# Four of the large input loads moved from the SP queue to the GpSimd queue, with a queue reset on GpSimd, in a hand-synchronised ReLU-and-row-sum kernel

A Trainium2 kernel in Tile, reviewed for correctness before it was run.

## The reference

~~~python
import numpy as np
def setup_inputs():
    batch, seq, dim = 32, 512, 1024
    return {
        "x": np.random.randn(batch, seq, dim).astype(np.float32),
    }
def reference(x: np.ndarray) -> np.ndarray:
    relu_x = np.maximum(x, 0)
    return np.sum(relu_x, axis=-1).astype(np.float32)
import numpy as _np_drawn
_drawn = setup_inputs
def setup_inputs():
    _np_drawn.random.seed(223192317)
    return _drawn()
~~~

## The kernel before

This version passed the check below.

~~~python
import concourse.bass as bass
import concourse.tile as tile
from concourse import mybir
F32 = mybir.dt.float32
RELU = mybir.ActivationFunctionType.Relu
MAX, ADD = mybir.AluOpType.max, mybir.AluOpType.add
P = 128
ROWS = 16
NBUF = 3
TWO = [[16], [16], [16], [8, 8], [8, 8], [7, 7], []]
ACT = [0, 0, 0, 0, 0, 2, 9]
DVE = [0, 0, 0, 0, 0, 0, 7]
TAIL = [8, 4]
START_PIECE, END_PIECE = 280, 260
PIECES = [240, 244]
EARLY = 1
def kernel_body(tc: tile.TileContext, x: bass.AP, out: bass.AP):
    nc = tc.nc
    sems = Semaphores(tc)
    tc.close()
    tc.compile()
    nc.cur_bb = nc.bb_map[tc.start_bb_name]
    body = nc.cur_bb.bb.instructions
    ends = list(body)
    body.clear()
    n_stores = relu_sum(nc, sems, x, out)
    body.extend(ends)
    nc.cur_bb = nc.bb_map[tc.start_bb_name + "_end"]
    nc.cur_bb.bb.instructions.clear()
    nums = sorted(s.num for s in (*sems.loads, sems.act, sems.dve))
    cleared = range(nums[0], nums[-1] + 1)
    assert len(cleared) == len(nums)
    nc.sync.sem_clear(cleared)
    nc.sync.wait_ge(sems.stored, 16 * n_stores).then_inc(sems.stored, -16 * n_stores)
    open_without_barrier(tc, EARLY)
class Semaphores:
    def __init__(self, tc: tile.TileContext):
        n = len(TWO) + len(TAIL) + 2 + len(PIECES)
        self.loads = [tc.alloc_semaphore(f"load{i}") for i in range(n)]
        self.act = tc.alloc_semaphore("act")
        self.dve = tc.alloc_semaphore("dve")
        self.stored = tc.alloc_semaphore("stored")
def relu_sum(nc, sems: Semaphores, x: bass.AP, out: bass.AP):
    x_flat = x.flatten_outer_dims()
    N, D = x_flat.shape
    NT = N // P
    NB = len(TWO)
    assert N == P * NT == P * ROWS * (NB + 1)
    assert sum(TAIL) == ROWS - 4 and START_PIECE + END_PIECE + sum(PIECES) == D
    bufs = [nc.alloc_sbuf_tensor(f"io{i}", [P, ROWS, D], F32) for i in range(NBUF)]
    res = nc.alloc_sbuf_tensor("res", [P, NT], F32)
    extra = len(PIECES) + 1
    parts = [
        nc.alloc_sbuf_tensor(f"piece{i}", [P, w + extra * (i + 1 == len(PIECES))], F32)
        for i, w in enumerate(PIECES)
    ]
    N1 = P * ROWS
    xf = x_flat[:N1].rearrange("(p m) d -> p m d", p=P)
    xv = x_flat[N1:].rearrange("(p m) d -> p m d", p=P)
    o_flat = out.rearrange("b s -> (b s)")
    of = o_flat[:N1].rearrange("(p m) -> p m", p=P)
    ov = o_flat[N1:].rearrange("(p m) -> p m", p=P)
    def rows(m, n):
        if m < ROWS:
            return xf[:, m : m + n, :]
        return xv[:, m - ROWS : m - ROWS + n, :]
    def sums(m, n):
        if m < ROWS:
            return of[:, m : m + n], res[:, m : m + n]
        return ov[:, m - ROWS : m - ROWS + n], res[:, m : m + n]
    n_load = n_act = n_dve = n_store = 0
    def load(dst, src, after=None):
        nonlocal n_load
        dma = nc.sync.dma_start(out=dst, in_=src)
        if after:
            dma.wait_op(sems.dve, after[1], "sem-ge")
        dma.then_inc(sems.loads[n_load], 16)
        n_load += 1
        return sems.loads[n_load - 1]
    def store(m, n, act, dve):
        nonlocal n_store
        dst, src = sums(m, n)
        nc.sync.wait_ge(sems.act, act)
        nc.sync.dma_start(out=dst, in_=src).wait_op(sems.dve, dve, "sem-ge").then_inc(
            sems.stored, 16
        )
        n_store += 1
    def clamp(ap, loaded):
        nonlocal n_act
        if n_act == 0:
            nc.scalar.preload_act_table(RELU).wait_op(loaded, 16, "sem-ge")
            loaded = None
        i = nc.scalar.activation(out=ap, in_=ap, func=RELU)
        if loaded is not None:
            i.wait_op(loaded, 16, "sem-ge")
        i.then_inc(sems.act, 1)
        n_act += 1
    def total(ap, m, n):
        nonlocal n_dve
        nc.vector.tensor_reduce(
            out=res[:, m : m + n], in_=ap, axis=mybir.AxisListType.X, op=ADD
        ).wait_op(sems.act, n_act, "sem-ge").then_inc(sems.dve, 1)
        n_dve += 1
    def act_row(ap, accum_out, loaded):
        nonlocal n_act
        i = nc.scalar.activation(out=ap, in_=ap, func=RELU, accum_out=accum_out)
        if loaded is not None:
            i.wait_op(loaded, 16, "sem-ge")
        i.then_inc(sems.act, 1)
        n_act += 1
    def dve_row(ap, accum_out, loaded):
        nonlocal n_dve
        i = nc.vector.tensor_scalar(
            out=ap,
            in0=ap,
            scalar1=0.0,
            scalar2=None,
            op0=MAX,
            op1=ADD,
            accum_out=accum_out,
        )
        if loaded is not None:
            i.wait_op(loaded, 16, "sem-ge")
        i.then_inc(sems.dve, 1)
        n_dve += 1
    freed = []
    m = 0
    for j in range(NB):
        buf = bufs[j % NBUF]
        loaded = load(buf[:, :, :], rows(m, ROWS), j >= NBUF and freed[j - NBUF])
        c = 0
        act_waits = dve_waits = loaded
        for n in TWO[j]:
            clamp(buf[:, c : c + n, :], act_waits)
            total(buf[:, c : c + n, :], m + c, n)
            act_waits = None
            c += n
        for _ in range(ACT[j]):
            act_row(buf[:, c, :], res[:, m + c : m + c + 1], act_waits)
            act_waits = None
            c += 1
        for _ in range(DVE[j]):
            dve_row(buf[:, c, :], res[:, m + c : m + c + 1], dve_waits)
            dve_waits = None
            c += 1
        assert c == ROWS
        freed.append((n_act, n_dve))
        m += ROWS
    buf = bufs[NB % NBUF]
    c = 0
    for n in TAIL:
        loaded = load(
            buf[:, c : c + n, :], rows(m, n), None if c else freed[NB - NBUF]
        )
        for i in range(n):
            if i % 2 == 0 or (n == 8 and i == 7):
                act_row(buf[:, c, :], res[:, m : m + 1], loaded if i == 0 else None)
            else:
                dve_row(buf[:, c, :], res[:, m : m + 1], loaded if i == 1 else None)
            c += 1
            m += 1
    flat = buf[:, :, :].rearrange("p c d -> p (c d)")
    src = rows(m, 4).rearrange("p c d -> p (c d)")
    at = c * D
    split = 2 * D
    b = split + START_PIECE
    end = split + D - END_PIECE
    last, w = parts[-1], PIECES[-1]
    others = [last[:, w + i : w + i + 1] for i in range(extra)]
    loaded = load(flat[:, at : at + b], src[:, :b])
    act_row(buf[:, c, :], res[:, m : m + 1], loaded)
    sums_act = n_act
    dve_row(buf[:, c + 1, :], res[:, m + 1 : m + 2], loaded)
    sums_dve = n_dve
    dve_row(flat[:, at + split : at + b], others[0], None)
    loaded = load(flat[:, at + end : at + 4 * D], src[:, end:])
    act_row(buf[:, c + 3, :], res[:, m + 3 : m + 4], loaded)
    dve_row(flat[:, at + end : at + 3 * D], others[1], loaded)
    arrived = []
    for part, n in zip(parts, PIECES):
        arrived.append(load(part[:, :n], src[:, b : b + n]))
        b += n
    assert b == end
    store(0, ROWS, *freed[0])
    store(ROWS, NT - ROWS - 2, sums_act, sums_dve)
    for i in range(len(PIECES) - 1):
        dve_row(parts[i][:, :], others[2 + i], arrived[i])
    nc.vector.wait_ge(arrived[-1], 16)
    nc.vector.tensor_scalar(
        out=last[:, :],
        in0=last[:, :],
        scalar1=0.0,
        scalar2=None,
        op0=MAX,
        op1=ADD,
        accum_out=res[:, NT - 2 : NT - 1],
    ).wait_op(sems.dve, n_dve, "sem-ge").then_inc(sems.dve, 1)
    n_dve += 1
    store(NT - 2, 2, n_act, n_dve)
    return n_store
def open_without_barrier(tc: tile.TileContext, n_loads: int):
    SP = mybir.EngineType.SP
    blocks = tc.nc.main_func.blocks
    opening = blocks[0].instructions
    body = next(b for b in blocks if b.name == tc.start_bb_name).instructions
    for i in list(opening):
        if isinstance(i, (mybir.InstDrain, mybir.InstEventSemaphore)):
            opening.remove(i)
    loads = [i for i in body if i.engine == SP][:n_loads]
    for i in loads:
        assert isinstance(i, mybir.InstDMACopy)
        body.remove(i)
    at = next(n for n, i in enumerate(opening) if i.engine == SP)
    opening[at:at] = loads
_INS = ['x']
_OUTS = [((32, 512), 'float32')]
def kernel(**inputs):
    import numpy as _np
    import concourse.bacc as _bacc
    import concourse.tile as _tile
    from concourse import mybir as _mybir
    from concourse.bass_utils import run_bass_kernel_spmd as _run
    nc = _bacc.Bacc("TRN2", target_bir_lowering=False, num_devices=1)
    arrays, args = {}, []
    for name in _INS:
        a = _np.ascontiguousarray(inputs[name])
        if a.dtype.kind in "iu":
            a = a.astype(_np.int64)
        arrays[f"in_{name}_dram"] = a
        args.append(nc.dram_tensor(f"in_{name}_dram", a.shape, _mybir.dt.from_np(a.dtype), kind="ExternalInput").ap())
    for i, (shape, dtype) in enumerate(_OUTS):
        dt = _mybir.dt.from_np(_np.dtype(dtype))
        args.append(nc.dram_tensor(f"out_{i}_dram", shape, dt, kind="ExternalOutput").ap())
    with _tile.TileContext(nc) as tc:
        kernel_body(tc, *args)
    r = _run(nc, [arrays], core_ids=[0])
    got = tuple(r.results[0][f"out_{i}_dram"] for i in range(len(_OUTS)))
    return got[0]
~~~

## The change

The kernel streams 128-partition blocks of x through three 64 KiB-per-partition buffers, and ScalarE and VectorE clamp and sum the rows. This version issues loads 2 to 5 from GpSimd as single-packet transfers, so that software-generated descriptors carry the middle of the stream while SP keeps the opening, the tail and the stores. Each moved load keeps its completion semaphore and its buffer-reuse wait. Once the consumers of block 5 are done, GpSimd waits for the four loads and resets its DMA state for their semaphores, so the kernel can be run again.

~~~diff
--- before.py
+++ after.py
@@ -13,8 +13,9 @@
 TAIL = [8, 4]
 START_PIECE, END_PIECE = 280, 260
 PIECES = [240, 244]
 EARLY = 1
+SOFT = (2, 3, 4, 5)
 def kernel_body(tc: tile.TileContext, x: bass.AP, out: bass.AP):
     nc = tc.nc
     sems = Semaphores(tc)
     tc.close()
@@ -70,9 +71,12 @@
         return ov[:, m - ROWS : m - ROWS + n], res[:, m : m + n]
     n_load = n_act = n_dve = n_store = 0
     def load(dst, src, after=None):
         nonlocal n_load
-        dma = nc.sync.dma_start(out=dst, in_=src)
+        if n_load in SOFT:
+            dma = nc.gpsimd.dma_start(out=dst, in_=src, single_packet=True)
+        else:
+            dma = nc.sync.dma_start(out=dst, in_=src)
         if after:
             dma.wait_op(sems.dve, after[1], "sem-ge")
         dma.then_inc(sems.loads[n_load], 16)
         n_load += 1
@@ -145,8 +149,14 @@
             c += 1
         assert c == ROWS
         freed.append((n_act, n_dve))
         m += ROWS
+    nc.gpsimd.wait_ge(sems.act, freed[SOFT[-1]][0])
+    nc.gpsimd.wait_ge(sems.dve, freed[SOFT[-1]][1])
+    for j in SOFT:
+        nc.gpsimd.wait_ge(sems.loads[j], 16)
+    first = sems.loads[SOFT[0]].num
+    nc.gpsimd.dma_reset(range(first, first + len(SOFT)))
     buf = bufs[NB % NBUF]
     c = 0
     for n in TAIL:
         loaded = load(
~~~

## The check

The check is the build for the chip, then a run in the instruction-level simulator with its race detector on. The run must end, and the outputs must be finite and agree with the reference within bounds. The ways it can end:

A. it passes
B. a data race: two accesses to the same memory (SBUF, PSUM or DRAM) that nothing orders, a PSUM bank conflict among them
C. a semaphore race: a wait that different increments can meet, or an increment or clear that is not ordered with a wait and can change what the wait sees
D. deadlock or hang: instructions wait on each other for ever, whether the build finds the cycle, the simulator stops, or the run times out
E. NaN or inf turns up in an output or on the way
F. wrong values: finite, but they differ from the reference by more than the check allows
G. a read of memory that was never written or still holds another tile's data, or an access out of bounds
H. the build refuses the kernel: no space, an operand or instruction that the hardware rules do not allow, or a check of the builder such as low-precision accumulation
I. the chip stops the program with an error

## The review, before the run

**Buffer reuse.** The counts in `freed` are (1,1), (2,2), (3,3), (5,5), (7,7), (11,9), (20,16). Load 2 fills a fresh buffer and has no wait. Loads 3, 4 and 5 wait on GpSimd for dve ≥ 1, 2 and 3. Load 6 on SP waits for 5 and the first tail load for 7. Each value is reached only after the `total` that reads the old block. Blocks 0 to 4 have no `act_row`, so the DVE count alone covers them. Splitting the loads over two queues loses nothing, because these waits never relied on queue order. Safe.

**Load completion.** Each load has its own semaphore, raised by 16. `n_load` is 2 to 5 exactly for blocks 2 to 5, so `SOFT` selects the intended ones. The first `clamp` of each of these blocks waits for 16. VectorE reaches their data through `sems.act`. Safe.

**Early load.** `open_without_barrier` moves the first SP instruction, which is still load 0. Safe.

**Deadlock.** GpSimd issues loads 2 to 5, then waits for act ≥ 11 and dve ≥ 9. Blocks 0 to 5 alone reach those values, and they need only loads 0 to 5. There is no cycle.

**`dma_reset` against the consumers.** Only ScalarE waits directly on loads 2 to 5, because `DVE[j]` is 0 there. Each of those waits comes before an act increment at or below 11. `nc.gpsimd.wait_ge(sems.act, freed[SOFT[-1]][0])` therefore orders the reset after them. The range `first` to `first + 4` is right if semaphore numbers ascend; the existing assert proves contiguity, not direction.

**Build.** Data and dtypes are unchanged with no cast, so a GpSimd DMA is legal. SBUF use does not grow. Each DMA moves 64 KiB per partition, and `single_packet=True` on it is a small build risk: if a descriptor is one 4 KiB row, an engine gets 128, above the 64-descriptor packet limit in the Trainium skill (DMA: Bandwidth & Descriptors). If the contiguous rows merge, it is about 8.

**The final clear, the least trusted place.** SP runs `nc.sync.sem_clear(cleared)` over all 13 load semaphores, `act` and `dve`. The end block's barrier is gone (`nc.cur_bb.bb.instructions.clear()`), so every other engine's wait on these semaphores must reach SP through some later increment.

For ScalarE and VectorE it does. Each of their waits precedes an increment of act or dve, and the last `store` waits for the totals, act ≥ 29 and dve ≥ 26.

The GpSimd waits carried by the load DMAs are covered too: load 5 completes only after they pass, and ScalarE's count depends on load 5.

The six new standalone waits are not covered: `wait_ge(sems.act, 11)`, `wait_ge(sems.dve, 9)` and the four `wait_ge(sems.loads[j], 16)`. After them GpSimd executes only `dma_reset`. It increments nothing, and SP waits on nothing that GpSimd does after issuing load 5.

SP can thus legally clear `act`, `dve` and the loads while GpSimd still sits in front of one of those waits. The wait would then never be met. `dma_reset` and the clear of the same four semaphores are unordered as well.

In simulated time GpSimd should pass these waits well before the tail ends, so a real hang or wrong sums are unlikely. A detector that works from ordering rather than timing should report a clear not ordered with a wait. An increment on GpSimd after the reset, waited on by SP before `sem_clear`, would close it.

**Numerics.** The arithmetic is unchanged.

Chances: A 25%, B 3%, C 59%, D 4%, E 1%, F 1%, G 1%, H 5%, I 1%.

Forecast: C

## The result

The version failed with a semaphore race.

~~~text
SemaphoreRace: SP (I-168) clears semaphore 102:load2 from 16 to 0 and is not ordered after Pool (I-133)'s wait for it >= 16, which this update can make false again: on hardware the wait may pass before that, after it, or never.
~~~

## The repair

A later version passed the same check. Against the failing version:

~~~diff
--- before.py
+++ after.py
@@ -28,16 +28,22 @@
     body.extend(ends)
     nc.cur_bb = nc.bb_map[tc.start_bb_name + "_end"]
     nc.cur_bb.bb.instructions.clear()
-    nums = sorted(s.num for s in (*sems.loads, sems.act, sems.dve))
-    cleared = range(nums[0], nums[-1] + 1)
-    assert len(cleared) == len(nums)
-    nc.sync.sem_clear(cleared)
+    nc.sync.wait_ge(sems.pool, 1)
+    nc.sync.sem_clear(span(sems.act, sems.dve, sems.pool, *sems.hard))
     nc.sync.wait_ge(sems.stored, 16 * n_stores).then_inc(sems.stored, -16 * n_stores)
     open_without_barrier(tc, EARLY)
+def span(*sems):
+    nums = sorted(s.num for s in sems)
+    assert nums[-1] - nums[0] + 1 == len(nums)
+    return range(nums[0], nums[-1] + 1)
 class Semaphores:
     def __init__(self, tc: tile.TileContext):
         n = len(TWO) + len(TAIL) + 2 + len(PIECES)
-        self.loads = [tc.alloc_semaphore(f"load{i}") for i in range(n)]
+        self.soft = [tc.alloc_semaphore(f"load{i}") for i in SOFT]
+        self.hard = [tc.alloc_semaphore(f"load{i}") for i in range(n) if i not in SOFT]
+        soft, hard = iter(self.soft), iter(self.hard)
+        self.loads = [next(soft if i in SOFT else hard) for i in range(n)]
+        self.pool = tc.alloc_semaphore("pool")
         self.act = tc.alloc_semaphore("act")
         self.dve = tc.alloc_semaphore("dve")
         self.stored = tc.alloc_semaphore("stored")
@@ -154,8 +160,9 @@
     nc.gpsimd.wait_ge(sems.dve, freed[SOFT[-1]][1])
     for j in SOFT:
         nc.gpsimd.wait_ge(sems.loads[j], 16)
-    first = sems.loads[SOFT[0]].num
-    nc.gpsimd.dma_reset(range(first, first + len(SOFT)))
+    nc.gpsimd.dma_reset(span(*sems.soft))
+    nc.gpsimd.sem_clear(span(*sems.soft))
+    nc.gpsimd.sem_inc(sems.pool, 1)
     buf = bufs[NB % NBUF]
     c = 0
     for n in TAIL:
~~~

## Which parts matter

Each of these was run through the same check:

- only the part of the repair at lines 40 to 40 (from `self.loads = [tc.alloc_semaphore(f"load{i}") for i in range(n)]`) of the failing version: was refused by the build ("AssertionError:  /   line 249, in kernel: kernel_body(tc, *args) /   line 33, in kernel_body: assert len(cleared) == len(nums)")
- the repair without its part at lines 157 to 158 (from `first = sems.loads[SOFT[0]].num`) of the failing version: deadlocked ("DeadlockException: Deadlock detected! / simulate(): machine quiescent with 1 timeline(s) still parked — deadlock: /   core 0 I-169: parked on SemWait { wait: SyncWait { sync_type: semaphore, id: 113, ant_name: Some("pool"), wait_mode: sem_ge_imm, wait_value: Some(1), wait_reg: None }, receive_overhead_ns: 0 }")

## Why

**The fault.** The change adds six standalone waits on GpSimd: `nc.gpsimd.wait_ge(sems.act, freed[SOFT[-1]][0])` (11), its `sems.dve` twin (9), and `nc.gpsimd.wait_ge(sems.loads[j], 16)` for j = 2 to 5. It leaves the old line `nc.sync.sem_clear(cleared)`, which zeroes all 13 load semaphores, `act` and `dve` from SP.

Before that clear, SP's last ordering point is `store(NT - 2, 2, n_act, n_dve)`, with act ≥ 29 and dve ≥ 26. Those counts come only from ScalarE and VectorE. They show that load 5 was issued and had landed, because ScalarE's clamp of block 5 waits for it. They show nothing about what GpSimd did after issuing load 5. GpSimd then performs the six waits and `dma_reset`, and increments nothing. The end block's barrier has been removed (`nc.cur_bb.bb.instructions.clear()`).

So no chain leads from GpSimd's wait for load2 ≥ 16 to SP's clear, and the clear makes that condition false again. That is the message: load2 goes from 16 to 0, "not ordered after Pool (I-133)'s wait for it >= 16".

The message names load2. With 13 loads starting at 100 (load2 is 102), `act` and `dve` would be 113 and 114. The checker may simply have met load2 first, while loads 3 to 5, `act` and `dve` have the same gap. That is inferred from the code.

**The repair.** GpSimd runs `nc.gpsimd.sem_inc(sems.pool, 1)` after its six waits, and SP runs `nc.sync.wait_ge(sems.pool, 1)` before its clear. That pair orders the `act` and `dve` clear after GpSimd's waits.

The soft load semaphores leave SP's range. `nc.gpsimd.sem_clear(span(*sems.soft))` clears them on the engine that waited for them. ScalarE's waits on them are also behind it: they precede act increments no later than the eleventh, and GpSimd has waited for 11. This is a real ordering, not a silenced check.

Grouping `soft` and `hard` in the allocation makes each of the two cleared ranges contiguous, which `span` asserts.

**The part runs.** The allocation part alone was refused. `pool` then sits between the loads and `act`, so the range holds 16 numbers against 15 in the list. That run says nothing about the race.

Without the GpSimd lines, the run deadlocked. In code order the missing increment belongs in `relu_sum`, after the reset; the waiter, SP's `wait_ge(sems.pool, 1)`, comes after `relu_sum` returns. Nothing ever raises `pool`. The two halves of the handshake are needed together: by the code, an increment that SP does not wait for would not order SP's clear (not run).

**Not settled.** No run shows whether moving the soft clear to GpSimd is needed. A smaller repair might keep one SP clear, with `pool` added to its list, plus the handshake (not run). Load2 was still 16 at SP's clear, so the reset had not zeroed it by then. What else `dma_reset` does is not shown.

## On a chip

Possibly: the Trainium skill (The Big Picture) says engines run in parallel and synchronise only through semaphores, so a GpSimd that reached its wait after SP's clear would wait for ever, as the tool message also allows. By the code GpSimd's six waits need only act 11 and dve 9 (loads 2 to 5 have landed by then), while the clear follows act 29 and dve 26, so this would take a long delay on GpSimd; no chip run is shown.

## The review in hindsight

The review forecast C and named the cause. The deciding step was following each engine's waits to something SP waits for, ending in "SP waits on nothing that GpSimd does after issuing load 5." It separated the waits carried by the load DMAs, which ScalarE's counts cover, from the six standalone ones, which nothing covers.

Its suggested fix, "An increment on GpSimd after the reset, waited on by SP before `sem_clear`", is the handshake in the repair. The repair also moves the soft clear to GpSimd, which the review did not ask for.

The build risk it raised over `single_packet=True` did not appear: the failing version got as far as the race report, and the repaired version keeps that argument and passes.

## What to carry to other kernels

When a kernel clears its semaphores by hand without a closing barrier, list every wait on each cleared semaphore and trace each one, through a later increment, to a wait on the clearing engine. Redo this list whenever a new engine starts waiting: here, by the code, the new waits should be met well before the clear, yet nothing told SP that they had passed. A handshake needs both halves: the wait without its increment deadlocked in the run of parts.
